# A change to a kernel

A Trainium2 kernel in raw Bass. Each change is traced through the code before it is run; then its result is given, and at the end why.

## The inputs

From the reference program:

~~~python
D_MODEL = 1024
BATCH = 1
SEQ = 256
DEPTH = 2
N_A_LAYERS = DEPTH // 2
N_B_LAYERS = DEPTH - N_A_LAYERS
N_DENSE = (DEPTH + 1) // 2
N_MOE = DEPTH // 2
CONV_K = 31
N_HEADS = 16
HEAD_DIM = D_MODEL // N_HEADS
MOBA_BLOCK = 256
MOBA_TOPK = 3
Q_CHUNK = 32
D_FF = ((8 * D_MODEL // 3 + 255) // 256) * 256
N_EXPERTS = 8
TOP_K_EXPERTS = 2
D_FF_EXPERT = 7 * D_MODEL // 2
ALPHA = (2.0 * DEPTH) ** 0.25
BETA = (8.0 * DEPTH) ** -0.25
LN_EPS = 1e-5
NEG_INF = -1e30
ADA_INIT = 0.5
DEPTH_2 = 1
CHUNK = 64
N_PREV_CHUNKS = 8
BAND = (N_PREV_CHUNKS + 1) * CHUNK
HEAD_DIM_2 = 64
N_HEADS_ATTN = 8
N_HEADS_RWKV = 8
D_ATTN = N_HEADS_ATTN * HEAD_DIM_2
D_RWKV = N_HEADS_RWKV * HEAD_DIM_2
REL_CLIP = 128
DECAY_LORA = 64
AAA_LORA = 64
MV_LORA = 32
GATE_LORA = 160
N_GROUPS = 4
EXPERTS_PER_GROUP = 8
N_EXPERTS_2 = N_GROUPS * EXPERTS_PER_GROUP
TOP_K_IN_GROUP = 2
D_EXPERT = 256
D_PLE = 256
DEEPNORM_ALPHA = (2 * DEPTH_2) ** 0.25
DEEPNORM_BETA = (8 * DEPTH_2) ** -0.25
Q0 = 0
def setup_inputs(seed=0):
    out = dict(first_inputs(seed))
    for name, value in second_inputs(seed + 1).items():
        if name != "x":
            out[name + "_2"] = value
    return out
def setup_inputs(seed=0):
    import zlib
    import numpy as np
    out = dict(_drawn_inputs(seed))
    spreads = {}
    factors = {'ada_b': 3.056,
     'conv_in_b': 4.486,
     'conv_dw_b': 4.397,
     'conv_norm_b': 5.362,
     'conv_out_b': 3.159,
     'kv_ada_b': 4.901,
     'router_b': 2.863,
     'rel_bias_2': 36.92,
     'decay_up_2': 7.658,
     'aaa_base_2': 6.919,
     'k_k_2': 54.183,
     'k_a_2': 8.0,
     'r_k_2': 3.43,
     'gn_g_2': 29.677,
     'gn_b_2': 38.956,
     'router_grp_bias_2': 8.0,
     'router_exp_bias_2': 21.713,
     'w_branch_attn_2': 2.682}
    for name, (base, spread) in spreads.items():
        noise = np.random.default_rng([zlib.crc32(name.encode()), seed]).standard_normal(out[name].shape)
        drawn = base * np.exp(spread * noise) if base else spread * noise
        out[name] = jnp.asarray(drawn.astype(out[name].dtype))
    for name, factor in factors.items():
        out[name] = (out[name] * factor).astype(out[name].dtype)
    return out
~~~

## The kernel

This version passes the check below. Parts that the changes do not touch are left out, as marked.

~~~python
import math
from contextlib import ExitStack
import concourse.bass as bass
from concourse import mybir
F32 = mybir.dt.float32
F32R = mybir.dt.float32r
I32 = mybir.dt.int32
ALU = mybir.AluOpType
ACT = mybir.ActivationFunctionType
# ... lines 10 to 16 stand in the diff
GN_EPS = 64e-5
NEG = -1e30
class Tally:
    def __init__(self, nc, ctx, known):
        self.nc, self.ctx, self.known = nc, ctx, known
        self.sems, self.count, self.marks = {}, {}, {}
        self.banks, self.rot, self.occupant = {}, {}, {}
    def sem(self, name):
        if name not in self.sems:
            self.sems[name] = self.ctx.enter_context(self.nc.semaphore(name.replace(" ", "_")))
        return self.sems[name]
    def mark(self, label, sem, value):
        self.marks[label] = (sem, value)
    def at(self, label):
        if label not in self.marks and not self.known:
            return self.sem("stored"), 1
        sem, value = self.marks.get(label) or self.known[label]
        return self.sem(sem), value
class Engine:
    def __init__(self, tally, eng, name):
        self.t, self.eng, self.name = tally, eng, name
        self.stage = "start"
        self.last = None
    def tick(self, label=None):
        name = f"{self.name} {self.stage}"
        self.t.count[name] = self.t.count.get(name, 0) + 1
        self.last = (name, self.t.count[name])
        if label:
            self.t.mark(label, *self.last)
        return self.t.sem(name)
    def own(self):
        return self.t.sem(self.last[0]), self.last[1]
# ... lines 49 to 60 left out
def col_rows():
    at, n = {}, 0
    for name, rows in (("conv_dw_w", 31), ("conv_dw_b", 1), ("conv_norm_g", 1), ("conv_norm_b", 1),
# ... lines 64 to 68 left out
        at[name] = n
        n += rows
    return at, n
def block_pair(nc, A, out, known):
    D, S = 1024, A["x"].shape[1]
    KT, TT = D // P, S // P
# ... lines 75 to 78 left out
    TAPS = A["conv_dw_w"].shape[1]
    PAD = TAPS - 1
    FF = A["ffn_w2"].shape[1]
    NP = FF // 256
    ROW, NROW = col_rows()
    NV = 14
    units = []
    def kmajor(w, c0, cols, kt=KT):
        return w[0:kt * P, c0:c0 + cols].rearrange("(k p) n -> p k n", p=P)
    def add(key, w, c0, cols=256, kt=KT, split=True, r0=0):
        src = w[r0:r0 + kt * P, c0:c0 + cols].rearrange("(k p) n -> p k n", p=P)
        units.append((key, split, kt, cols, src))
    def ada(l, v0, v1):
        for j in range(4 * v0, 4 * v1):
            add(("ada", l, j), A["ada_w"][l], 256 * j, split=False)
    ada(0, 0, 2)
    w = A["conv_in_w"][0]
    for j in range(4):
# ... lines 97 to 106 stand in the diff
        add(("ffn2", j), w2, 0, D, 2, r0=256 * j)
        for _ in range(3):
            if late:
                key = late.pop(0)
                add(key, A["ada_w"][1], 256 * key[2], split=False)
    for j in range(NP):
        add(("ffn a", j), w13, 256 * j)
        add(("ffn b", j), w13, FF + 256 * j)
# ... lines 115 to 126 left out
    for i in range(m1.units):
        units.append(((m1.name, i), True, KT // 2, 512, None))
    moe_src = {}
    w13, w2 = A["moe_w13"][0], A["moe_w2"][0]
    for n in range(m1.N):
        e, c = divmod(n, m1.per)
        for h in range(2):
            for what, c0 in ((0, 512 * c), (2, m1.f + 512 * c)):
                src = w13[e, 512 * h:512 * h + 512, c0:c0 + 512].rearrange("(k p) n -> p k n", p=P)
                moe_src[m1.first + m1.unit(n, what + h)] = [src[:, 2 * i:2 * i + 2, :] for i in range(2)]
# ... lines 137 to 174 left out
    at_unit = {u[0]: n for n, u in enumerate(units)}
# ... lines 176 to 178 left out
    with ExitStack() as ctx:
        T = Tally(nc, ctx, known)
# ... lines 181 to 187 left out
        arena = nc.sbuf_base
        Hh, Hl = sb("Hh", [P, KT, S], F32R), sb("Hl", [P, KT, S], F32R)
        g_at = nc.sbuf_base
        Gh, Gl = sb("Gh", [P, KT, S], F32R), sb("Gl", [P, KT, S], F32R)
        GhF = nc.alloc_sbuf_tensor_at("GhF", [P, KT, S], F32, offset=g_at)
        GlF = nc.alloc_sbuf_tensor_at("GlF", [P, KT, S], F32, offset=g_at + 4 * KT * S)
        tA, tB, tD, scr, tC = (sb(n, [P, KT, S]) for n in ("tA", "tB", "tD", "scr", "tC"))
        xg_hi = nc.alloc_sbuf_tensor_at("xg_hi", [P, 8, KT, P], F32R, offset=arena)
        xg_lo = nc.alloc_sbuf_tensor_at("xg_lo", [P, 8, KT, P], F32R, offset=arena + 4 * 8 * KT * P)
        cols = sb("cols", [P, KT, NROW])
        mods = sb("mods", [P, NV, KT])
        uT_at = nc.sbuf_base
        uT = sb("uT", [P, KT, PAD + S])
        psel = nc.alloc_sbuf_tensor_at("psel", [P, TT, 8 * P], F32R, offset=uT_at)
        gb = sb("gb", [P, KT])
        ident = sb("ident", [P, P])
        means = sb("means", [P, P])
        mh_at = nc.sbuf_base
        mh = sb("mh", [P, 8, P], F32R)
        stat = nc.alloc_sbuf_tensor_at("stat", [P, 2, S], F32, offset=mh_at)
        eps = sb("eps", [P, 2])
        warm = sb("warm", [P, 1])
        alibi = sb("alibi", [P, 3 * P])
        pr = sb("pr", [P, 3, 3 * P])
        prT = sb("prT", [P, 3, 3 * P])
        small = sb("small", [P, 3, 6])
        ones = sb("ones", [P, P])
        before = sb("before", [P, P])
        slots = sb("slots", [P, 8 * P])
# ... lines 217 to 223 stand in the diff
        RT = pr[:, :, :].rearrange("p a b -> p (a b)")[:, 0:12 * TT * EM].rearrange("p (r a e) -> p r a e", r=12, a=TT)
        m_iu = sb("m_iu", [P, P])[:, :]
        eLC = sb("eLC", [P, 4, 4])
        rmax = sb("rmax", [P, TT, 8])
        pos = sb("pos", [P, 9, TT, GM])
        gates = sb("gates", [P, 9, TT, GM])
        mask = sb("mask", [P, 9, GM])
# ... lines 231 to 238 left out
        def weights(n):
            key, split, kt, c, _ = units[n]
            if split:
# ... lines 242 to 246 left out
        GROUPS = {"A": [0, 1, 2, 3], "B": [4, 5], "C": [6, 7], "D": [4, 5, 6, 7]}
        def take(pe, job, group="A"):
            i = T.rot.get(group, 0)
            T.rot[group] = i + 1
            b = GROUPS[group][i % len(GROUPS[group])]
            if T.occupant.get(b):
                pe.eng.wait_ge(*T.at("ev " + T.occupant[b]))
            T.occupant[b] = job
            T.banks[job] = b
            return bank[b]
        def ps(job):
            return bank[T.known.get("bank", {}).get(job, 0)]
# ... lines 259 to 261 left out
        def col(name, kt, i=0):
            r = ROW[name] + i
            return cols[:, kt, r:r + 1]
        flat = lambda t: t[:, :, :].rearrange("p a b -> p (a b)")
# ... lines 266 to 272 left out
        prF, prTF, sF, gF = flat(pr), flat(prT), flat(scr), flat(GhF)
# ... lines 274 to 299 left out
        def split_hi(act, upto):
            while nxt["act"] <= min(upto, len(units) - 1):
                n = nxt["act"]
                if units[n][4] is None:
                    break
                nxt["act"] += 1
                key, split, kt, c, _ = units[n]
                if not split:
                    continue
                i = split_before[n]
                landed(act, n)
                if i >= SPLIT:
                    act.eng.wait_ge(T.sem("unit_done"), after_split(i - SPLIT) + 1)
                nc.scalar.activation(ring_hi[:, i % SPLIT, 0:kt * c], ring_raw[:, n % RAW, 0:kt * c],
                                     ACT.Copy).then_inc(T.sem("hi_done"), 1)
        def split_lo(dve, upto):
            while nxt["dve"] <= min(upto, len(units) - 1):
                n = nxt["dve"]
                if units[n][4] is None:
                    break
                nxt["dve"] += 1
                key, split, kt, c, _ = units[n]
                if not split:
                    continue
                i = split_before[n]
                landed(dve, n)
                dve.eng.wait_ge(T.sem("hi_done"), i + 1)
                if i >= SPLIT:
                    dve.eng.wait_ge(T.sem("unit_done"), after_split(i - SPLIT) + 1)
                nc.vector.tensor_tensor(ring_lo[:, i % SPLIT, 0:kt * c], ring_raw[:, n % RAW, 0:kt * c],
                                        ring_hi[:, i % SPLIT, 0:kt * c].bitcast(F32),
                                        ALU.subtract).then_inc(T.sem("lo_done"), 1)
# ... lines 332 to 483 left out
        def rwkv_act(act):
# ... lines 485 to 487 left out
            run(tB[0:64, 7, :], tB[0:64, 4, :], ACT.Tanh).then_inc(act.tick("tanh w"), 1)
            run(tB[:, 5:7, :], tB[:, 5:7, :], ACT.Sigmoid).then_inc(act.tick("sigmoid g"), 1)
            for j in range(2):
                act.eng.wait_ge(*T.at(f"mm zw {j}"))
                for i in range(2):
                    run(tC[:, 2 * j + i, :], ps(f"zw {j}")[:, i * S:(i + 1) * S], ACT.Sigmoid,
                                 bias=col("decay_base_2", 2 * j + i)).then_inc(act.tick(f"ev zw {j}"), 1)
                act.eng.wait_ge(*T.at(f"mm za {j}"))
                for i in range(2):
                    run(tC[:, 4 + 2 * j + i, :], ps(f"za {j}")[:, i * S:(i + 1) * S], ACT.Sigmoid,
                                 bias=col("aaa_base_2", 2 * j + i)).then_inc(act.tick(f"ev za {j}"), 1)
# ... lines 499 to 507 left out
            act.eng.wait_ge(*T.at("ld done"))
            run(tC[:, 0:4, :], tD[:, 0:4, :], ACT.Square).then_inc(act.tick("k squared"), 1)
            act.eng.wait_ge(*T.at("norm2"))
            run(tC[:, 0:4, :], tC[:, 0:4, :], ACT.Sqrt).then_inc(act.tick("norm"), 1)
            act.eng.wait_ge(*T.at("L done"))
            act.eng.wait_ge(*T.at("mm wa 1.1"))
            run(GhF[:, 0:4, :], four(uF[:, 0:1024]), ACT.Exp).then_inc(act.tick(), 1)
            run(GhF[:, 4:8, :], four(uF[:, 0:1024]), ACT.Exp, scale=-1.0).then_inc(act.tick(), 1)
# ... lines 516 to 559 left out
            run(GhF[:, 0:4, :], yT, ACT.Square).then_inc(act.tick("y squared"), 1)
            for j in range(2):
                act.eng.wait_ge(*T.at(f"mm gv {j}"))
                run(GhF[:, 4 + 2 * j:6 + 2 * j, :], ps(f"gv {j}")[:, :].rearrange("p (k t) -> p k t", k=2),
                             ACT.Sqrt, scale=1.0 / 64, bias=eps[:, 1:2]).then_inc(act.tick(f"ev gv {j}"), 1)
# ... lines 565 to 567 left out
        def rwkv_dve(dve):
# ... lines 569 to 576 left out
            for k in range(4):
                ts(tD[:, k, :], tA[:, 4 + k, :], col("k_k_2", k), None, ALU.mult).then_inc(dve.tick(), 1)
# ... lines 579 to 586 left out
            tt(four(uF[:, 1024:2048]), four(uF[:, 0:1024]), tC[:, 0:4, :], ALU.subtract).then_inc(dve.tick("L done"), 1)
# ... lines 588 to 596 left out
            tt(tD[:, 0:4, :], tD[:, 0:4, :], tC[:, 0:4, :], ALU.mult).then_inc(dve.tick(), 1)
            dve.eng.wait_ge(*dve.own())
            for k in range(4):
                ts(tC[:, k, :], tC[:, 4 + k, :], 1.0, col("k_a_2", k), ALU.subtract, ALU.mult).then_inc(dve.tick(), 1)
            dve.eng.wait_ge(*dve.own())
            tt(tC[:, 4:8, :], tC[:, 4:8, :], tD[:, 0:4, :], ALU.mult).then_inc(dve.tick(), 1)
            dve.eng.wait_ge(*dve.own())
            for k in range(4):
                stt(tA[:, 4 + k, :], tC[:, k, :], 1.0, tA[:, 4 + k, :], ALU.add, ALU.mult).then_inc(dve.tick(), 1)
            dve.eng.wait_ge(*dve.own())
            for k in range(4):
                stt(tC[:, k, :], tA[:, 4 + k, :], col("r_k_2", k), tA[:, k, :], ALU.mult, ALU.mult).then_inc(dve.tick(), 1)
# ... lines 609 to 611 left out
            tt(rt_, rt_, GhF[:, 0:4, :], ALU.mult).then_inc(dve.tick(), 1)
            tt(kt_, kt_, GhF[:, 4:8, :], ALU.mult).then_inc(dve.tick(), 1)
            tt(bt_, bt_, GhF[:, 4:8, :], ALU.mult).then_inc(dve.tick(), 1)
# ... lines 615 to 626 left out
            for a in range(TT):
                for q in range(2):
# ... lines 629 to 644 left out
                    tt(by_head(XA), four(mSt), bc4(ident[:, :]), ALU.add).then_inc(dve.tick(f"TX {n} 0"), 1)
# ... lines 646 to 648 left out
                    def add(job):
                        dve.eng.wait_ge(*T.at("mm " + job))
                        tt(by_head(XA), by_head(XA), four(ps(job)[:, :]), ALU.add).then_inc(dve.tick("ev " + job), 1)
# ... lines 652 to 685 left out
            nc.vector.reciprocal(GhF[:, 4:8, :], GhF[:, 4:8, :]).then_inc(dve.tick(), 1)
            dve.eng.wait_ge(*dve.own())
            tt(yT, yT, GhF[:, 4:8, :], ALU.mult).then_inc(dve.tick(), 1)
            dve.eng.wait_ge(*dve.own())
            for k in range(4):
                ts(yT[:, k, :], yT[:, k, :], col("gn_g_2", k), col("gn_b_2", k), ALU.mult, ALU.add).then_inc(dve.tick(), 1)
# ... lines 692 to 722 left out
        def moe_pe(pe, m, H):
# ... lines 724 to 751 left out
            last.then_inc(pe.tick(f"mm {nm} count"), 1)
# ... lines 753 to 795 left out
            def turn(n):
# ... lines 797 to 802 left out
                last.then_inc(pe.tick(f"mm {nm} turn {n}"), 1)
# ... lines 804 to 886 left out
        def moe_act(act, m):
# ... lines 888 to 903 left out
            def turned(n):
                eng.wait_ge(*T.at(f"mm {nm} turn {n}"))
# ... lines 906 to 918 left out
            for j in range(4):
                act.eng.wait_ge(*T.at(f"mm {nm} tok {j}"))
                dst, _, src = tok_parts(m, j)
# ... lines 922 to 927 left out
            if m.groups > 1:
                for a in range(TT):
                    run(RT[:, 3, a, 0:m.groups], RT[:, 4, a, 0:m.groups], ACT.Exp,
                                 bias=rmax[:, a, 4:5], accum_out=rmax[:, a, 5:6]).then_inc(act.tick(f"{nm} exps"), 1)
# ... lines 932 to 968 left out
        def moe_dve(dve, m):
# ... lines 970 to 1031 left out
            dve.eng.wait_ge(*T.at(f"mm {nm} count"))
# ... lines 1033 to 1068 left out
            nc.vector.tensor_copy(tot, cb[:, 2 * E:3 * E]).then_inc(dve.tick(f"ev {nm} count"), 1)
# ... lines 1070 to 1112 left out
            def hidden(n):
                eng.wait_ge(*T.at(f"{nm} silu {n}"))
                eng.wait_ge(*T.at(f"{nm} up {n} 3"))
                if n >= 2:
                    eng.wait_ge(*T.at(f"mm {nm} turn {n - 2}"))
# ... lines 1118 to 1124 left out
            def turned(n):
# ... lines 1126 to 1169 left out
        def when_full(engine, m):
            engine.eng.wait_ge(*T.at(f"{m.name} overflow"))
            return engine.eng.If(engine.eng.value_load(overflow[0:1, 0:1], min_val=0, max_val=4 * S) > SLOTS)
        def rest_sp(sp, m, w_gate, w_up, w_down):
            eng, R = sp.eng, lambda what: T.sem(f"{m.name}_rest_{what}")
# ... lines 1175 to 1190 left out
        def rest_pe(pe, m, H):
            mm, eng, R = nc.tensor.matmul, pe.eng, lambda what: T.sem(f"{m.name}_rest_{what}")
            per, total = rest_chunks(eng, m)
            with when_full(pe, m):
                if H is tD:
                    eng.wait_ge(R("h"), KT)
                with eng.Fori(0, total) as n:
# ... lines 1198 to 1201 left out
                    for what in range(2):
                        eng.wait_ge(R("load"), n * 96 + 32 * (what + 1))
# ... lines 1204 to 1217 left out
        def rest_act(act, m):
            eng, R = act.eng, lambda what: T.sem(f"{m.name}_rest_{what}")
# ... lines 1220 to 1226 left out
        def rest_dve(dve, m, again=None):
            tt, eng, R = nc.vector.tensor_tensor, dve.eng, lambda what: T.sem(f"{m.name}_rest_{what}")
            per, total = rest_chunks(eng, m)
            dve.eng.wait_ge(*T.at(f"{m.name} done"))
            with when_full(dve, m):
# ... lines 1232 to 1238 left out
                with eng.Fori(0, m.E) as e:
                    with eng.Fori(0, per) as c:
# ... lines 1241 to 1247 left out
                        eng.wait_ge(R("dve"), n * 7 + 2)
                        tt(rest_h, rest_h, bank[2][:, 0:S].unsqueeze(1).to_broadcast([P, 2, S]), ALU.mult)\
                            .then_inc(R("dve"), 1)
                        eng.wait_ge(R("pe"), n * 4 + 4)
                        for j in range(4):
                            o = tC[:, 2 * j:2 * j + 2, :]
# ... lines 1254 to 1308 stand in the diff
                if i < heads:
                    h = i
                    act.eng.wait_ge(*T.at(f"{name} max {h}"))
                    sm = small[:, h % 3, :]
                    run(pr[:, h % 3, 0:P], pr[:, h % 3, 0:P], ACT.Exp, bias=sm[:, 0:1],
                                 accum_out=sm[:, 2:3]).then_inc(act.tick(), 1)
                    run(pr[:, h % 3, P:3 * P], pr[:, h % 3, P:3 * P], ACT.Exp, bias=sm[:, 1:2],
# ... lines 1316 to 1327 left out
        def softmax_rest(dve, name, heads, bias, lo, hi):
            tt, ts, stt = nc.vector.tensor_tensor, nc.vector.tensor_scalar, nc.vector.scalar_tensor_tensor
            dve.eng.wait_ge(*T.at("alibi"))
            for i in range(heads + 5):
                if i < heads:
# ... lines 1333 to 1337 left out
                    for c0, w in ((0, P), (P, 2 * P)) if bias(h, 0, P)[1] is None else ((0, 3 * P),):
                        tab, slope = bias(h, c0, w)
# ... lines 1340 to 1364 left out
        def _(eng):
# ... lines 1366 to 1370 left out
            rows = tA[:, 0:4, :].rearrange("p k t -> p (k t)")
            sp.eng.wait_ge(*T.at("rows cleared"))
            flat = lambda ap: ap
# ... lines 1374 to 1392 left out
            rest = A["tok_mix_2"].shape[1] - D
# ... lines 1394 to 1432 left out
            for n, (key, split, kt, c, src) in enumerate(units):
# ... lines 1434 to 1439 left out
                if key == ("gb", 0):
                    sp.eng.wait_ge(*T.at("m1 done"))
# ... lines 1442 to 1474 left out
        def _(eng):
            pool = Engine(T, eng, "pool")
            eng.memset(tA[:, 0:4, :], 0.0).then_inc(pool.tick("rows cleared"), 1)
            eng.memset(scr[:, 0, :], 0.0).then_inc(pool.tick("c padded"), 1)
            eng.memset(ident[:, :], 0.0).then_inc(pool.tick(), 1)
            pool.eng.wait_ge(*pool.own())
            eng.affine_select(out=ident[:, :], in_=ident[:, :], compare_op=ALU.not_equal, fill=1.0,
                                        base=0, pattern=[[-1, P]], channel_multiplier=1).then_inc(pool.tick("ident"), 1)
# ... lines 1483 to 1485 left out
            eng.memset(uT[:, :, 0:PAD], 0.0).then_inc(pool.tick("u padded"), 1)
# ... lines 1487 to 1512 left out
            pool.eng.wait_ge(*T.at("a1 done"))
# ... lines 1514 to 1530 left out
            eng.memset(uT[:, :, PAD - 1:PAD], 0.0).then_inc(pool.tick("u padded again"), 1)
            pool.eng.wait_ge(*T.at("shifted"))
            eng.memset(gu2, 0.0).then_inc(pool.tick("gu2 cleared"), 1)
            pool.eng.wait_ge(*T.at("a2 done"))
            pool.eng.wait_ge(*T.at("Gh b2"))
# ... lines 1536 to 1543 left out
        def _(eng):
# ... lines 1545 to 1552 left out
            def unit_end(ins, n, job=None):
                ins.then_inc(T.sem("unit_done"), 1)
# ... lines 1555 to 1573 left out
            def rows_of(key, job, Xh, Xl):
                n = at_unit[key]
                b = take(pe, job)
# ... lines 1577 to 1587 left out
            to_turn = []
            def adaptive(l, j, turned):
                n = at_unit[("ada", l, j)]
                if j % 2 == 0:
                    take(pe, f"ada {l} {j // 2}")
                b = bank[T.banks[f"ada {l} {j // 2}"]]
                ready(n)
                w, _ = weights(n)
                for k in range(KT):
                    q = 32 * (k % 4)
                    last = mm(b[q:q + 32, (j % 2) * 256:(j % 2) * 256 + 256], cpad[:, k, :], w[:, k, :],
                              start=(k < 4), stop=(k >= 4), skip_group_check=True)
# ... lines 1600 to 1606 stand in the diff
                o = turned(l, p)
                pe.eng.wait_ge(*T.at(f"row {l} {p}"))
                for i in range(4):
                    last = mm(o[:, i:i + 1], ada_row((l, p))[:, i * P:(i + 1) * P], ones[:, 0:1],
                              start=True, stop=True)
                last.then_inc(pe.tick(f"mm turn {l} {p}"), 1)
            def transposes(job, pairs, group="A"):
                b = take(pe, job, group)
                for o, src in pairs:
                    last = nc.tensor.transpose(b[:, o * P:(o + 1) * P], src, ident[:, :])
                last.then_inc(pe.tick("mm " + job), 1)
            def ln_stats(name, z):
                b = take(pe, "ln " + name)
# ... lines 1620 to 1624 left out
                b = take(pe, "lv " + name)
# ... lines 1626 to 1629 left out
            pe.eng.wait_ge(*T.at("rows landed"))
            pe.eng.wait_ge(*T.at("ident"))
            rows = tA[:, 0:4, :].rearrange("p k t -> p (k t)")
            for j in range(2):
                transposes(f"cols {j}", [(k, rows[:, (4 * j + k) * P:(4 * j + k + 1) * P]) for k in range(4)])
            pe.eng.wait_ge(*T.at("x landed"))
            x_in = tB[:, :, :].rearrange("p (a k) t -> p a (k t)", a=TT)
# ... lines 1637 to 1639 left out
            pe.stage = "conv"
            pe.eng.wait_ge(*T.at("ccol"))
            pe.eng.wait_ge(*T.at("routing constants"))
            b = take(pe, "turn first", "B")
            first = lambda l, p: b[:, 4 * p:4 * p + 4]
            for j in range(8):
                adaptive(0, j, first)
            turn_row(first)
            pe.eng.wait_ge(*T.at("Hh conv"))
            pe.eng.wait_ge(*T.at("Hl conv"))
            for j in range(4):
# ... lines 1651 to 1668 stand in the diff
            acc = [take(pe, f"ffn acc {i}", "D") for i in range(4)]
            late = list(range(24))
            def turned(l, p):
                if p % 2 == 0:
                    take(pe, f"turn {l} {p // 2}")
                return bank[T.banks[f"turn {l} {p // 2}"]][:, 4 * (p % 2):4 * (p % 2) + 4]
            def ffn_down(j):
                n = at_unit[("ffn2", j)]
# ... lines 1677 to 1691 left out
                T.mark(f"ffn down {j}", "unit_done", n + 1)
                for _ in range(3):
                    if late:
                        adaptive(1, late.pop(0), turned)
                        if not late:
                            turn_row(turned)
            for j in range(NP):
                columns(("ffn a", j), f"ffn a {j}", Hh, Hl)
# ... lines 1700 to 1705 left out
            pe.eng.wait_ge(*T.at("Hh kv"))
            pe.eng.wait_ge(*T.at("Hl kv"))
# ... lines 1708 to 1717 left out
            pe.eng.wait_ge(*T.at("Hl wo"))
# ... lines 1719 to 1727 left out
            pe.eng.wait_ge(*T.at("Hh b2"))
            pe.eng.wait_ge(*T.at("Hl b2"))
# ... lines 1730 to 1739 left out
            pe.eng.wait_ge(*T.at("Gh b2"))
            pe.eng.wait_ge(*T.at("Gl b2"))
# ... lines 1742 to 1751 left out
            pe.eng.wait_ge(*T.at("Hl mix"))
# ... lines 1753 to 1763 left out
            pe.eng.wait_ge(*T.at("Hl ple"))
# ... lines 1765 to 1775 left out
        def _(eng):
# ... lines 1777 to 1782 left out
            def ln(name):
# ... lines 1784 to 1791 left out
                run(stat[:, 0, :], ps("lv " + name)[:, 0:S], ACT.Sqrt, bias=eps[:, 0:1]).then_inc(act.tick(f"ev lv {name}"), 1)
                T.mark(f"std {name}", *act.last)
            def row_out(l, p):
                split_hi(act, at_unit[("ada", l, 2 * p + 1)] + 2)
                act.eng.wait_ge(*T.at(f"mm ada {l} {p}"))
                n = at_pair[(l, p)]
                if n >= 3:
                    act.eng.wait_ge(*T.at("mm turn %d %d" % pairs[n - 3]))
                run(ada_row((l, p)), ps(f"ada {l} {p}")[:, :], ACT.Copy).then_inc(act.tick(f"ev ada {l} {p}"), 1)
                T.mark(f"row {l} {p}", *act.last)
            split_hi(act, 0)
            for j in range(2):
                act.eng.wait_ge(*T.at(f"mm cols {j}"))
                run(cols[:, 4 * j:4 * j + 4, :],
                             ps(f"cols {j}")[:, :].rearrange("p (k r) -> p k r", r=P)[:, :, 0:NROW], ACT.Copy).then_inc(act.tick(f"ev cols {j}"), 1)
            act.eng.wait_ge(*act.own())
            act.eng.wait_ge(*T.at("c padded"))
            run(cpad[:, :, 0], cols[:, :, ROW["c"]], ACT.Silu).then_inc(act.tick("ccol"), 1)
# ... lines 1810 to 1813 left out
            act.stage = "conv"
            for p in range(4):
                row_out(0, p)
            halves_hi("conv", Hh, tD)
            T.mark("Hh conv", *act.last)
            for j in range(4):
                split_hi(act, at_unit[("conv g", j)] + 2)
                act.eng.wait_ge(*T.at(f"mm conv g {j}"))
                for b in range(2):
                    k = 2 * j + b
                    run(tC[:, k, :], ps(f"conv g {j}")[:, b * S:(b + 1) * S], ACT.Sigmoid,
# ... lines 1825 to 1831 stand in the diff
                for k in (2 * j, 2 * j + 1):
                    run(tD[:, k, :], tA[:, k, :], ACT.Silu, bias=col("conv_norm_b", k),
                                 scale=col("conv_norm_g", k)).then_inc(act.tick(), 1)
                T.mark(f"f convo {j}", *act.last)
# ... lines 1836 to 1841 stand in the diff
                    act.eng.wait_ge(*T.at(f"mm {job} {j}"))
                    act.eng.wait_ge(*T.at(f"mods {l} {v}"))
                    for b in range(2):
                        k = 2 * j + b
                        run(tB[:, k, :], ps(f"{job} {j}")[:, b * S:(b + 1) * S], ACT.Identity,
                                     scale=mod(l, v, k), bias=gb[:, k:k + 1] if bias else 0.0).then_inc(act.tick(f"ev {job} {j}"), 1)
# ... lines 1848 to 1855 stand in the diff
            late = list(range(24))
            for j in range(NP + 1):
                if j < NP:
                    split_hi(act, at_unit[("ffn b", j)] + 2)
                    act.eng.wait_ge(*T.at(f"mm ffn a {j}"))
                    if j >= 4:
                        act.eng.wait_ge(*T.at(f"fh {j - 4}"))
                        act.eng.wait_ge(*T.at(f"fl {j - 4}"))
                    run(tB[:, 2 * (j % 4):2 * (j % 4) + 2, :],
                                 ps(f"ffn a {j}")[:, :].rearrange("p (k t) -> p k t", k=2), ACT.Silu).then_inc(act.tick(f"ev ffn a {j}"), 1)
                    act.eng.wait_ge(*T.at(f"f ffn {j}"))
                    if j >= 4:
                        act.eng.wait_ge(*T.at(f"ffn down {j - 4}"))
                    g = 2 * (j % 4)
                    run(Gh[:, g:g + 2, :], tC[:, g:g + 2, :], ACT.Copy).then_inc(act.tick(f"fh {j}"), 1)
                if j:
                    for _ in range(3):
                        if late:
                            i = late.pop(0)
                            if i % 2:
                                row_out(1, i // 2)
            split_hi(act, at_unit[("ffn2", NP - 1)] + 3)
            for i in range(4):
                act.eng.wait_ge(*T.at(f"ffn down {NP - 1}"))
                act.eng.wait_ge(*T.at("mods 0 5"))
                for b in range(2):
                    k = 2 * i + b
                    run(tB[:, k, :], ps(f"ffn acc {i}")[:, b * S:(b + 1) * S], ACT.Identity,
                                 scale=mod(0, 5, k)).then_inc(act.tick(f"ev ffn acc {i}"), 1)
                T.mark(f"gated ffn {i}", *act.last)
# ... lines 1886 to 1906 left out
            for j in range(4):
                split_hi(act, at_unit[("q", j)] + 2)
                act.eng.wait_ge(*T.at(f"mm q {j}"))
                run(tD[:, 2 * j:2 * j + 2, :], ps(f"q {j}")[:, :].rearrange("p (k t) -> p k t", k=2),
                             ACT.Copy, scale=0.125).then_inc(act.tick(f"ev q {j}"), 1)
# ... lines 1912 to 1919 left out
            act.eng.wait_ge(*T.at("m1 done"))
            for k in range(KT):
                run(tD[:, k, :], tC[:, k, :], ACT.Identity, scale=mod(1, 5, k)).then_inc(act.tick(f"gated m1 {k}"), 1)
# ... lines 1923 to 1941 left out
            for key, dst, sc in (("q2", Q2, 0.125), ("k2", K2, 1.0)):
                for j in range(2):
                    split_hi(act, at_unit[(key, j)] + 2)
                    act.eng.wait_ge(*T.at(f"mm {key} {j}"))
                    run(dst[:, 2 * j:2 * j + 2, :],
                                 ps(f"{key} {j}")[:, :].rearrange("p (k t) -> p k t", k=2), ACT.Copy, scale=sc).then_inc(act.tick(f"ev {key} {j}"), 1)
# ... lines 1948 to 1995 left out
        def _(eng):
# ... lines 1997 to 2025 left out
            def affine(g, b, i):
                dve.eng.wait_ge(*dve.own())
                for k in range(KT):
                    ts(xT[:, k, :], tA[:, k, :], col(g, k, i), col(b, k, i), ALU.mult, ALU.add).then_inc(dve.tick(), 1)
                T.mark(f"x {g} {i}", *dve.last)
                dve.eng.wait_ge(*dve.own())
            def residual(name, job, key, l=None):
                for j in range(4):
                    if key:
                        split_lo(dve, at_unit[(key, j)] + 2)
                    dve.eng.wait_ge(*T.at(f"gated {job} {j}"))
                    for k in (2 * j, 2 * j + 1):
                        stt(tA[:, k, :], xT[:, k, :], ALPHA, tB[:, k, :], ALU.mult, ALU.add).then_inc(dve.tick(f"z {name} {k}"), 1)
            split_lo(dve, 0)
            dve.eng.wait_ge(*T.at("ev cols 1"))
            for l in range(2):
                for v in (1, 2, 4, 5):
                    c = cols[:, :, ROW["ada_b"] + VEC(l, v)]
                    nc.vector.tensor_scalar(c, c, 1.0, None, ALU.add).then_inc(dve.tick(), 1)
            c = cols[:, :, ROW["kv_ada_b"] + 1]
            nc.vector.tensor_scalar(c, c, 1.0, None, ALU.add).then_inc(dve.tick("bias"), 1)
            dve.stage = "conv"
            def biased(job, vectors):
                for i, (l, v) in enumerate(vectors):
                    dve.eng.wait_ge(*T.at(f"mm turn {l} {2 * v + 1}"))
                for i, (l, v) in enumerate(vectors):
                    row = ROW["ada_b"] + VEC(l, v) if l < 2 else ROW["kv_ada_b"] + v
                    tt(mods[:, VEC(l, v), :], ps(job)[:, 8 * i:8 * i + 8], cols[:, :, row], ALU.add)\
                        .then_inc(dve.tick("ev " + job), 1)
                for l, v in vectors:
                    T.mark(f"mods {l} {v}", *dve.last)
            dve.eng.wait_ge(*T.at("bias"))
            biased("turn first", [(0, 0), (0, 1)])
            for j in range(4):
                dve.eng.wait_ge(*T.at(f"ev x {j}"))
# ... lines 2061 to 2066 stand in the diff
                dve.eng.wait_ge(*T.at(f"gate {j}"))
                dve.eng.wait_ge(*T.at("u padded"))
                for b in range(2):
# ... lines 2070 to 2090 stand in the diff
                if j < NP:
                    split_lo(dve, at_unit[("ffn b", j)] + 2)
                    dve.eng.wait_ge(*T.at(f"mm ffn b {j}"))
                    dve.eng.wait_ge(*T.at(f"ev ffn a {j}"))
                    if j >= 4:
                        dve.eng.wait_ge(*T.at(f"fh {j - 4}"))
                        dve.eng.wait_ge(*T.at(f"ffn down {j - 4}"))
                    g = 2 * (j % 4)
                    tt(tC[:, g:g + 2, :], tB[:, g:g + 2, :],
                                ps(f"ffn b {j}")[:, :].rearrange("p (k t) -> p k t", k=2), ALU.mult).then_inc(dve.tick(f"ev ffn b {j}"), 1)
                    T.mark(f"f ffn {j}", *dve.last)
# ... lines 2102 to 2104 left out
                if j:
                    for _ in range(3):
                        if late:
                            i = late.pop(0)
                            if i == 23 or (i >= 5 and i % 4 == 1):
                                split_lo(dve, at_unit[("ada", 1, i)] + 2)
                                v = 5 if i == 23 else (i - 5) // 4
                                biased(f"turn 1 {v}", [(1, v)])
            split_lo(dve, at_unit[("ffn2", NP - 1)] + 3)
            residual("ln1", "ffn", None)
# ... lines 2115 to 2117 left out
            modulate("kv", 2, 1, 0, tD)
            halves_lo("kv", Hl, tD, Hh)
            T.mark("Hl kv", *dve.last)
# ... lines 2121 to 2137 left out
            for k in range(KT):
                dve.eng.wait_ge(*T.at(f"gated m1 {k}"))
                stt(tA[:, k, :], xT[:, k, :], ALPHA, tD[:, k, :], ALU.mult, ALU.add).then_inc(dve.tick(f"z ln3 {k}"), 1)
            ln("ln3")
            dve.eng.wait_ge(*dve.own())
            for k in range(KT):
                ts(tA[:, k, :], tA[:, k, :], col("ln_g", k, 3), col("ln_b", k, 3), ALU.mult, ALU.add).then_inc(dve.tick(f"z ln4 {k}"), 1)
# ... lines 2145 to 2153 left out
            dve.eng.wait_ge(*T.at("u padded again"))
# ... lines 2155 to 2174 left out
            dve.eng.wait_ge(*T.at("bias landed"))
# ... lines 2176 to 2219 left out
            for k in range(KT):
                stt(tA[:, k, :], xT[:, k, :], ALPHA2, tC[:, k, :], ALU.mult, ALU.add).then_inc(dve.tick(f"z ln6 {k}"), 1)
# ... lines 2222 to 2234 left out
            for j in range(4):
# ... lines 2236 to 2241 left out
                for k in (2 * j, 2 * j + 1):
                    stt(tA[:, k, :], xT[:, k, :], ALPHA2, tB[:, k, :], ALU.mult, ALU.add).then_inc(dve.tick(f"z ln7 {k}"), 1)
            ln("ln7")
            dve.eng.wait_ge(*dve.own())
            for k in range(KT):
                ts(tD[:, k, :], tA[:, k, :], col("ln_g_2", k, 2), col("ln_b_2", k, 2), ALU.mult, ALU.add).then_inc(dve.tick(), 1)
# ... lines 2248 to 2256 left out
def kernel(**inputs):
# ... lines 2258 to 2264 left out
        A = {name: nc.dram_tensor(f"in_{name}", arrays[f"in_{name}"].shape,
                                  _mybir.dt.from_np(arrays[f"in_{name}"].dtype), kind="ExternalInput").ap()
             for name in _INS}
        out = nc.dram_tensor("out_0", inputs["x"].shape, _mybir.dt.float32, kind="ExternalOutput").ap()
        return nc, block_pair(nc, A, out, known)
    _, known = program({})
    nc, _ = program(known)
    r = _run(nc, [arrays], core_ids=[0])
    return r.results[0]["out_0"]
~~~

## The check

Each version is built for the chip and then run in the instruction-level simulator with its race detector on. The run must end, and the outputs must be finite and agree with the reference within bounds. A version can fail by a data race, a semaphore race, a deadlock, NaN or inf, wrong values, a read of memory that it has not written, or a refusal by the build. The simulator fills memory that was never written with NaN and refuses most reads of bytes that still belong to an earlier tile. The race detector takes semaphore waits and drains, with what follows from them, as order. Queue order serves between TensorE's matmuls and transposes, except in the row-tile case below; on another engine it does not order a compute instruction's write after an earlier compute instruction's read, whatever the distance. It also counts as data races, when nothing orders them, two engines on one PSUM bank and 32-partition quadrant, reads included; two matmuls from different row tiles of one tiling mode into one bank and quadrant; and two Pool instructions in which different Q7 cores both read or both write the same 16 partitions, the cores being counted from each operand's start partition. A wait on an engine's compute instruction covers its earlier compute instructions. Most reads of SBUF or PSUM bytes last written under another tensor's name are refused, padding included.

## Change 1, to the kernel above

~~~diff
--- before.py
+++ after.py
@@ -10,7 +10,7 @@
 AX = mybir.AxisListType.X
 P = 128
 UNIT = 2048
-POOL_BLOCKS = 3
+PE_BLOCKS = 3
 SLOTS = 128
 RAW, SPLIT = 6, 3
 LN_EPS = 1e-5
@@ -97,10 +97,12 @@
         add(("conv a", j), w, 256 * j)
         add(("conv g", j), w, D + 256 * j)
     ada(0, 2, 6)
-    for j in range(8):
+    for j in range(4):
         add(("ada", 2, j), A["kv_ada_w"], 256 * j, split=False)
     for j in range(4):
         add(("conv_out", j), A["conv_out_w"][0], 256 * j)
+    for j in range(4, 8):
+        add(("ada", 2, j), A["kv_ada_w"], 256 * j, split=False)
     w13, w2 = A["ffn_w13"][0], A["ffn_w2"][0]
     late = [("ada", 1, j) for j in range(24)]
     def down(j):
@@ -217,7 +219,9 @@
         part = sb("part", [P, 1])
         lower = sb("lower", [P, 8, 8])
         EM, GM = 32, 4
+        pselT_at = nc.sbuf_base
         pselT = sb("pselT", [P, 8, S], F32R)
+        convd = nc.alloc_sbuf_tensor_at("convd", [P, KT, S], F32, offset=pselT_at)
         first_slot = {m.name: sb(f"first_slot_{m.name}", [P, m.E]) for m in (m1, m2)}
         rw = sb("rw", [P, KT, EM + GM])
         rbias = sb("rbias", [P, EM + GM])
@@ -1254,55 +1258,50 @@
                             tt(o, o, bank[4 + j][:, :].rearrange("p (k t) -> p k t", k=2), ALU.add)\
                                 .then_inc(R("dve"), 1)
                         eng.wait_ge(R("dve"), n * 7 + 7)
-        def conv_ready(engine, blocks):
-            for k in blocks:
-                engine.eng.wait_ge(*T.at(f"ev conv a {k // 2}"))
-            engine.eng.wait_ge(*T.at("ev cols 1"))
-            engine.eng.wait_ge(*T.at("mm cols 1"))
-            engine.eng.wait_ge(*T.at("u padded"))
-        def conv_dve(dve, blocks):
-            taps = []
-            conv_ready(dve, blocks)
-            for i in range(TAPS):
-                for k in blocks:
-                    if i == 0:
-                        ins = nc.vector.tensor_scalar(tA[:, k, :], uT[:, k, 0:S], col("conv_dw_w", k, 0),
-                                                      col("conv_dw_b", k), ALU.mult, ALU.add)
-                    else:
-                        dve.eng.wait_ge(*taps[-len(blocks)])
-                        ins = nc.vector.scalar_tensor_tensor(tA[:, k, :], uT[:, k, i:i + S],
-                                                             col("conv_dw_w", k, i), tA[:, k, :],
-                                                             ALU.mult, ALU.add)
-                    ins.then_inc(dve.tick(f"z conv {k}"), 1)
-                    taps.append(dve.own())
-        pool_blocks = range(KT - POOL_BLOCKS, KT)
-        product = lambda i, k: tD[:, 2 * (k - pool_blocks[0]) + i % 2, :]
+        pe_blocks = range(KT - PE_BLOCKS, KT)
+        pe_taps = [(k, i) for k in pe_blocks for i in range(TAPS)]
+        tiles = lambda t, n: [t[:, P * i:P * i + P] for i in range(n)]
+        diag = dict(zip(pe_taps, tiles(flat(GhF), 16) + tiles(flat(GlF), 16) + tiles(flat(convd), 16)
+                        + tiles(prF, 9) + tiles(prTF, 9) + tiles(flat(tB), 16) + tiles(flat(tD), 16)))
+        conv_order, taps_left = [], list(pe_taps)
+        for j in range(8, 24):
+            conv_order.append(("ada", j))
+            for _ in range(6):
+                if taps_left:
+                    conv_order.append(("tap", taps_left.pop(0)))
+        conv_order += [("tap", t) for t in taps_left]
+        def conv_dve(dve, blocks, done, count=None):
+            left = [(k, i) for i in range(TAPS) for k in blocks if (k, i) not in done][:count]
+            for k, i in left:
+                if i == 0:
+                    ins = nc.vector.tensor_scalar(tA[:, k, :], uT[:, k, 0:S], col("conv_dw_w", k, 0),
+                                                  col("conv_dw_b", k), ALU.mult, ALU.add)
+                else:
+                    dve.eng.wait_ge(*done[k, i - 1])
+                    ins = nc.vector.scalar_tensor_tensor(tA[:, k, :], uT[:, k, i:i + S],
+                                                         col("conv_dw_w", k, i), tA[:, k, :],
+                                                         ALU.mult, ALU.add)
+                ins.then_inc(dve.tick(f"z conv {k}"), 1)
+                done[k, i] = dve.own()
         def conv_pool(pool):
-            conv_ready(pool, pool_blocks)
-            for k in pool_blocks:
-                nc.gpsimd.tensor_scalar(tA[:, k, :], uT[:, k, 0:S], col("conv_dw_w", k, 0), col("conv_dw_b", k),
-                                        ALU.mult, ALU.add).then_inc(pool.tick(f"sum 0 {k}"), 1)
-            for i in range(1, TAPS):
-                for k in pool_blocks:
-                    pool.eng.wait_ge(*T.at(f"sum {i - 1} {k}"))
-                    pool.eng.wait_ge(*T.at(f"tap {i} {k}"))
-                    nc.gpsimd.tensor_tensor(tA[:, k, :], tA[:, k, :], product(i, k), ALU.add)\
-                        .then_inc(pool.tick(f"sum {i} {k}"), 1)
-                    T.mark(f"z conv {k}", *pool.last)
+            pool.eng.wait_ge(*T.at("ev cols 1"))
+            for n, (k, i) in enumerate(pe_taps):
+                if n == 66:
+                    pool.eng.wait_ge(*T.at("mm x 3"))
+                if n == 82:
+                    pool.eng.wait_ge(*T.at("Hl conv"))
+                nc.gpsimd.tensor_scalar(diag[k, i], ident[:, :], col("conv_dw_w", k, i), None, ALU.mult)\
+                    .then_inc(pool.tick(f"diag {k} {i}"), 1)
         def conv_act(act, row_out):
-            conv_ready(act, pool_blocks)
-            act.eng.wait_ge(*T.at("Hl conv"))
-            rows = [(0, p) for p in range(4, 12)] + [(2, p) for p in range(4)]
-            for i in range(1, TAPS):
-                for k in pool_blocks:
-                    if i > 2:
-                        act.eng.wait_ge(*T.at(f"sum {i - 2} {k}"))
-                    nc.scalar.activation(product(i, k), uT[:, k, i:i + S], ACT.Identity,
-                                         scale=col("conv_dw_w", k, i)).then_inc(act.tick(f"tap {i} {k}"), 1)
-                if i % 5 in (2, 4) and rows:
-                    row_out(*rows.pop(0))
-            for pair in rows:
-                row_out(*pair)
+            for what, which in conv_order:
+                if what == "ada" and which % 2:
+                    row_out(0, which // 2)
+                if what == "tap" and which[1] == TAPS - 1:
+                    k = which[0]
+                    act.eng.wait_ge(*T.at(f"mm dw {k}"))
+                    nc.scalar.activation(tA[:, k, :], ps(f"dw {k}")[:, 0:S], ACT.Identity, bias=col("conv_dw_b", k))\
+                        .then_inc(act.tick(f"ev dw {k}"), 1)
+                    T.mark(f"z conv {k}", *act.last)
         def softmax_exp(act, name, heads, dst):
             run = nc.scalar.activation
             for i in range(heads + 3):
@@ -1600,7 +1599,7 @@
                 unit_end(last, n, f"ada {l} {j // 2}" if j % 2 else None)
                 if j % 2:
                     to_turn.append((l, j // 2))
-                    if len(to_turn) > 1:
+                    if turned and len(to_turn) > 1:
                         turn_row(turned)
             def turn_row(turned):
                 l, p = to_turn.pop(0)
@@ -1651,18 +1650,36 @@
                 columns(("conv a", j), f"conv a {j}", Hh, Hl)
                 columns(("conv g", j), f"conv g {j}", Hh, Hl)
             b2 = take(pe, "turn rest", "B")
-            rest = lambda l, p: b2[:, 4 * (p - 4 if l == 0 else 8 + p):][:, 0:4]
-            for j in range(8, 24):
-                adaptive(0, j, rest)
-            for j in range(8):
-                adaptive(2, j, rest)
+            rest = lambda l, p: b2[:, 4 * (p - 4):4 * (p - 4) + 4]
+            for what, which in conv_order:
+                if what == "ada":
+                    adaptive(0, which, rest)
+                    continue
+                k, i = which
+                if i == 0:
+                    dw = take(pe, f"dw {k}", "C")
+                    pe.eng.wait_ge(*T.at(f"ev conv a {k // 2}"))
+                pe.eng.wait_ge(*T.at(f"diag {k} {i}"))
+                last = mm(dw[:, 0:S], diag[k, i], uT[:, k, i:i + S], start=(i == 0), stop=(i == TAPS - 1))
+                if i == TAPS - 1:
+                    last.then_inc(pe.tick(f"mm dw {k}"), 1)
             turn_row(rest)
             ln_stats("conv", tA)
+            for j in range(4):
+                adaptive(2, j, None)
             pe.eng.wait_ge(*T.at("Gh conv"))
             pe.eng.wait_ge(*T.at("Gl conv"))
             for j in range(4):
                 columns(("conv_out", j), f"out0 {j}", Gh, Gl)
+                if j == 0:
+                    b3 = take(pe, "turn kv", "B")
+                    for _ in range(2):
+                        turn_row(lambda l, p: b3[:, 4 * p:4 * p + 4])
             ln_stats("ln0", tA)
+            for j in range(4, 8):
+                adaptive(2, j, None)
+            for _ in range(2):
+                turn_row(lambda l, p: b3[:, 4 * p:4 * p + 4])
             pe.stage = "ffn"
             pe.eng.wait_ge(*T.at("Hh ffn"))
             pe.eng.wait_ge(*T.at("Hl ffn"))
@@ -1825,7 +1842,7 @@
                                  bias=col("conv_in_b", k, 1)).then_inc(act.tick(f"ev conv g {j}"), 1)
                 T.mark(f"gate {j}", *act.last)
             conv_act(act, row_out)
-            split_hi(act, at_unit[("conv_out", 2)])
+            split_hi(act, at_unit[("conv_out", 1)])
             ln("conv")
             for j in range(4):
                 act.eng.wait_ge(*T.at(f"normed conv {j // 2}"))
@@ -1836,6 +1853,8 @@
                 act.eng.wait_ge(*act.own())
                 run(Gh[:, 2 * j:2 * j + 2, :], tD[:, 2 * j:2 * j + 2, :], ACT.Copy).then_inc(act.tick(f"hi convo {j}"), 1)
             T.mark("Gh conv", *act.last)
+            for p in range(2):
+                row_out(2, p)
             def gated(l, v, key, job, bias=None):
                 for j in range(4):
                     split_hi(act, at_unit[(key, j)] + 2)
@@ -1848,8 +1867,10 @@
                     T.mark(f"gated {job} {j}", *act.last)
             act.eng.wait_ge(*T.at("gb"))
             gated(0, 2, "conv_out", "out0", True)
-            split_hi(act, at_unit[("ffn b", 0)] + 1)
+            split_hi(act, at_unit[("ffn b", 0)])
             ln("ln0")
+            for p in (2, 3):
+                row_out(2, p)
             halves_hi("ffnin", Hh, tD)
             T.mark("Hh ffn", *act.last)
             act.stage = "ffn"
@@ -2061,6 +2082,7 @@
             modulate("conv", 0, 1, 0, tD)
             halves_lo("conv", Hl, tD, Hh)
             T.mark("Hl conv", *dve.last)
+            done = {}
             for j in range(4):
                 split_lo(dve, at_unit[("conv g", j)] + 2)
                 dve.eng.wait_ge(*T.at(f"mm conv a {j}"))
@@ -2070,21 +2092,26 @@
                     k = 2 * j + b
                     stt(uT[:, k, PAD:PAD + S], ps(f"conv a {j}")[:, b * S:(b + 1) * S],
                                  col("conv_in_b", k), tC[:, k, :], ALU.add, ALU.mult).then_inc(dve.tick(f"ev conv a {j}"), 1)
-            conv_dve(dve, range(0, KT - POOL_BLOCKS))
-            split_lo(dve, at_unit[("conv_out", 2)])
-            biased("turn rest", [(0, v) for v in range(2, 6)] + [(2, 0), (2, 1)])
+                dve.eng.wait_ge(*dve.own())
+                if j < 3:
+                    conv_dve(dve, range(0, 2), done, 10)
+            conv_dve(dve, range(0, 2), done)
+            conv_dve(dve, range(2, KT - PE_BLOCKS), done)
+            split_lo(dve, at_unit[("conv_out", 1)])
+            biased("turn rest", [(0, v) for v in range(2, 6)])
             ln("conv")
             halves_lo("convo", Gl, tD, Gh)
             T.mark("Gl conv", *dve.last)
             dve.eng.wait_ge(*T.at("mods 0 2"))
             tt(gb[:, :], cols[:, :, ROW["conv_out_b"]], mods[:, VEC(0, 2), :], ALU.mult).then_inc(dve.tick("gb"), 1)
             residual("ln0", "out0", "conv_out")
-            split_lo(dve, at_unit[("ffn b", 0)] + 1)
+            split_lo(dve, at_unit[("ffn b", 0)])
             ln("ln0")
             affine("ln_g", "ln_b", 0)
             modulate("ffnin", 0, 4, 3, tD)
             halves_lo("ffnin", Hl, tD, Hh)
             T.mark("Hl ffn", *dve.last)
+            biased("turn kv", [(2, 0), (2, 1)])
             dve.stage = "ffn"
             late = list(range(24))
             for j in range(NP + 1):
~~~

### Trace

**1. The diff, hunk by hunk.**
- `POOL_BLOCKS` becomes `PE_BLOCKS = 3`.
- Units: `("ada", 2, 4..7)` move behind the four `conv_out` units. The count is unchanged.
- `convd` is an F32 view over `pselT`.
- `conv_dve` takes a `done` dict. `conv_pool` now builds diagonal matrices. `conv_act` evacuates `dw k` from PSUM into `tA`.
- `adaptive` may skip turning. PE interleaves taps (group C) with ada units, and adds `turn kv` (group B).
- ACT and DVE get earlier split limits, new `row_out(2, p)` places, and `biased("turn kv")`.

**2. Diagonal storage.** There are 3·31 = 93 taps. The tiles number 16+16+16+9+9+16+16 = 98: `pr` has 3·384 = 1152 = 9·128 floats, and each [P,8,256] buffer has 16 tiles. Indices 0..47 are G and `convd`, 48..65 `pr`/`prT`, 66..81 `tB`, 82..92 `tD`. The `n == 66` and `n == 82` waits sit exactly at the `tB` and `tD` starts.

**3. Do those waits cover the old readers?** `tB` holds `x_in`, read by PE transposes up to job `x 3`; "mm x 3" covers them. `tD` is read by `halves_hi("conv", Hh, tD)` on ACT and `halves_lo("conv", Hl, tD, Hh)` on DVE. The latter consumes `Hh`, so "Hl conv" carries both. Earlier uses of `pr`/`prT`, if any, are in omitted lines.

**4. Pool operands.** `ident` was written by Pool's `affine_select` and is now read on Pool. `conv_pool` waits on "ev cols 1", which ACT reaches after "mm cols 1", and PE issued that after `T.at("ident")`. The chain orders the read. DVE's updates of `cols` hit ada_b and kv_ada_b rows, not `conv_dw_w`. All operands are SBUF and start at partition 0, so each core keeps to its own partitions.

**5. The Pool queue position.** Could "routing constants" lie behind `conv_pool`, whose "Hl conv" wait needs PE past that label? The removed version waited for "ev conv a", which also needs PE past it, so the call already follows those constants in the passing program.

**6. Tap matmul.** `mm(dw[:, 0:S], diag[k, i], uT[:, k, i:i + S])`: F32 [128,128] by F32 [128,256], output 1 KiB in one bank. The last column read is 30+256 = 286 = PAD+S, in range. A diagonal transposed is itself, giving w·u; the bias arrives in ACT's Identity. Start only at i = 0 and stop at 30. Between taps the ada matmuls go to group A and turns to group B, so no other `start` clears the bank. Zeros times finite `u` yield no NaN.

**7. `uT` readiness.** For k=5, "ev conv a 2"; for k=6,7, "ev conv a 3". Both labels mark the second half's tick. DVE waited for "u padded" before writing, so the pad is covered. Later taps of the same k rest on the first wait.

**8. Banks 6 and 7.** dw 5 takes 6, dw 6 takes 7, dw 7 takes 6 after "ev dw 5". Tap (5,30) is index 30, in the slot of ada 13; tap (7,0) is index 62, in the slot of ada 18. ACT runs rows 4, 5, 6, then ev dw 5, then row 7, matching PE's order. Index 92 falls in ada 23's slot. No cycle arises. `ffn acc 2` and `3` later wait for ev dw 7 and ev dw 6.

**9. DVE taps.** At j=0, ten entries give i=0..4 for k=0,1, after `dve.eng.wait_ge(*dve.own())`. At j=1, i=5..9; at j=2, i=10..14; the rest follow. Each i>0 waits on `done[k, i - 1]`. Removed `conv_ready` waits: DVE waited "ev cols 1" before its bias updates, which implies "mm cols 1" (PE's reads of `tA` rows), and "u padded" stands in the loop. Blocks 2..4 start after all u writes. The final "z conv k" mark is tap 30.

**10. `tA` blocks 5..7 on ACT.** Each write follows "mm dw k". Statistics depend on the "z conv" labels, and ACT marks them. The exact waits in `ln_stats` and `ln` are omitted, though the labels keep their names.

**11. Group A rotation.** After ada 0 4..11 come ln conv, lv conv, ada 2 0, ada 2 1, out0 0..3, ln ln0, lv ln0, ada 2 2, ada 2 3. Does out0 2 deadlock on "ev ada 2 0"? ACT runs `row_out(2, p)` before `gated`, so no. ada 2 2 waits ev out0 2, which `gated` supplies before `ln("ln0")`.

**12. Raw ring of six.** Number ada 0 23 as 0, ada 2 0..3 as 1..4, conv_out 0..3 as 5..8, ada 2 4..7 as 9..12, ffn a 0 as 13, ffn b 0 as 14. Before `ln("conv")`, ACT and DVE split up to 6, needing unit 0 freed; PE finishes it before ln. Unit 7 would need ada 2 0, which PE runs after ln; the limit was lowered to `conv_out, 1`. Before `ln("ln0")` the limit is 14, needing unit 8, split in `gated` and `residual`. Unsplit units hit `continue` before `landed`. Split ring: conv_out 1 is index 9 and needs index 6; ffn b 0 is 13 and needs 10. Both are complete.

**13. Turns.** `turn_row(rest)` empties the list after (0,11). The `None` calls queue (2,0),(2,1), popped after out0 0; ACT has produced both rows. Row (2,2) waits turn (0,11), row (2,3) waits turn (2,0): both earlier. Columns 4p match `8 * i` in `biased`. `turn kv` takes bank 4 after "ev turn first". `ffn acc 0` takes bank 4 after "ev turn kv", which DVE issues after "Hl ffn" needing only turn 2 3, issued by PE before its ffn waits. No cycle.

**14. Live ranges.** `cpad` is read after both layer norms, but `adaptive(1, ...)` already did that. Could row slots now used around `ln0` overlap its scratch? `ada_row` and `ln` are in omitted lines; nothing printed shows an overlap.

**15. Names.** G is rewritten as `Gh`/`Gl` by ACT and DVE before `columns` reads it, after PE's taps through the norm. `convd` and `pselT` are both 8192 bytes, and `convd` is written and read under its own name. `tB` and `tD` are overwritten only after statistics that follow the taps.

**16. Weighing.** No printed line leaves a fault. The riskiest new access is Pool's overwrite of `tD` at tap 82, closed by `pool.eng.wait_ge(*T.at("Hl conv"))`. Residual risk is in the unseen row storage, norm scratch and early uses of `pr`. The forecast is a pass.

Verdict before the run: it passes the check (chance of passing: 80 in 100).

### Result

The version passed the check. It also gave the right result on a Trainium2 chip.

## Why change 1 passed

A near version deadlocked:

~~~text
DeadlockException: Deadlock detected!
simulate(): machine quiescent with 49 timeline(s) still parked — deadlock:
  core 0 I-17562: parked on SemWait { wait: SyncWait { sync_type: semaphore, id: 104, ant_name: Some("raw_landed4"), wait_mode: sem_ge_imm, wait_value: Some(224), wait_reg: None }, receive_overhead_ns: 4 }
  core 0 I-205: parked on SemWait { wait: SyncWait { sync_type: semaphore, id: 110, ant_name: Some("unit_done"), wait_mode: sem_ge_imm, wait_value: Some(33), wait_reg: None }, receive_overhead_ns: 0 }
[cut]
~~~

From that version to this one (the hunks that bear on the fault; 5 others are left out):

~~~diff
--- before.py
+++ after.py
@@ -98,8 +98,10 @@
         add(("conv g", j), w, D + 256 * j)
     ada(0, 2, 6)
-    for j in range(8):
+    for j in range(4):
         add(("ada", 2, j), A["kv_ada_w"], 256 * j, split=False)
     for j in range(4):
         add(("conv_out", j), A["conv_out_w"][0], 256 * j)
+    for j in range(4, 8):
+        add(("ada", 2, j), A["kv_ada_w"], 256 * j, split=False)
     w13, w2 = A["ffn_w13"][0], A["ffn_w2"][0]
     late = [("ada", 1, j) for j in range(24)]
@@ -1664,5 +1666,5 @@
             turn_row(rest)
             ln_stats("conv", tA)
-            for j in range(8):
+            for j in range(4):
                 adaptive(2, j, None)
             pe.eng.wait_ge(*T.at("Gh conv"))
@@ -1837,5 +1843,5 @@
                 T.mark(f"gate {j}", *act.last)
             conv_act(act, row_out)
-            split_hi(act, at_unit[("conv_out", 2)])
+            split_hi(act, at_unit[("conv_out", 1)])
             ln("conv")
             for j in range(4):
@@ -2090,5 +2098,5 @@
             conv_dve(dve, range(0, 2), done)
             conv_dve(dve, range(2, KT - PE_BLOCKS), done)
-            split_lo(dve, at_unit[("conv_out", 2)])
+            split_lo(dve, at_unit[("conv_out", 1)])
             biased("turn rest", [(0, v) for v in range(2, 6)])
             ln("conv")
~~~

The easiest place to break was the six-slot raw ring (`RAW, SPLIT = 6, 3`) before `ln("conv")`. PE runs `adaptive(2, j, None)` only after `ln_stats("conv", tA)`, and those statistics need ACT and DVE.

Counting all units from 0, the near version has `("ada", 2, 0..7)` at 32 to 39 and `conv_out` at 40 to 43. `split_hi(act, at_unit[("conv_out", 2)])`, and `split_lo` likewise, asked for unit 40 first. That unit is the seventh load of slot 4, and 7·32 = 224 is the value in the `raw_landed4` wait. The other wait, `unit_done` at 33, is likely the loader holding unit 38 until unit 32, ada 2 0, ends. That unit lies behind the statistics, so the cycle closes. The message names no engines, so the ACT or DVE waiter and the loader are likely identities. The bodies of `landed`, `ln` and the load loop are left out.

Here `for j in range(4):` puts `conv_out` at 36 to 39, and `split_hi(act, at_unit[("conv_out", 1)])` with its `split_lo` twin stops at 37. Unit 37 reuses the slot of unit 31, the last one before the statistics. The `("ffn b", 0)` limit stops at 45, which needs 39, conv_out 3. The rule comes from the code, and the message confirms it.

The trace in hindsight. The forecast was right. Step 12 decided it: its relative 6 and 7 are units 37 and 38, and its 14 and 8 are 45 and 39. All recount correctly, and it names the lowered limit.

Step 13 is false in "needing only turn 2 3": `biased("turn kv", [(2, 0), (2, 1)])` waits for `mm turn 2 1` and `mm turn 2 3`. PE issues both before its ffn waits, so no cycle follows.

Step 16 ranked the `tD` overwrite as riskiest; the near run shows the ring limit to be at least as delicate.

Step 5 rested on an unseen call site, and steps 3, 10 and 14 left doubts on omitted lines. The pass settles that early `pr` uses, norm waits and row storage cause no failure in the check.

To carry over. When work on an in-order queue moves behind a statistics step, number the streamed units again and check that each prefetch made before that step reuses only ring slots whose last user was issued earlier.
